# Filler matmuls on a shared zero tile that keep TensorE busy through the thin stretches of several phases

A Trainium2 kernel in raw Bass, reviewed for correctness before it was run.

## The reference

~~~python
import jax, jax.numpy as jnp
from jax import lax
import numpy as np
D_MODEL = 1024
BATCH = 1
SEQ = 2048
DEPTH = 2
N_META = 16
BLOCK = 128
ROPE_THETA = 10000.0
NORM_EPS = 1e-6
NEG_INF = -1e30
A_HEADS = 16
A_KV_HEADS = 2
A_HEAD_DIM = D_MODEL // A_HEADS
A_GROUP = A_HEADS // A_KV_HEADS
A_WINDOW = 128
A_Q_W = A_HEADS * A_HEAD_DIM
A_KV_W = A_KV_HEADS * A_HEAD_DIM
A_QKV = A_Q_W + 2 * A_KV_W
B_HEADS = 16
B_NOPE = 64
B_ROPE = 32
B_V = 64
B_Q_RANK = D_MODEL // 4
B_KV_RANK = D_MODEL // 8
B_IN = B_Q_RANK + B_KV_RANK + B_ROPE
N_GROUPS = 4
EXPERTS_PER_GROUP = 8
N_EXPERTS = N_GROUPS * EXPERTS_PER_GROUP
TOP_K = 2
D_EXPERT = D_MODEL // 4
MOE_BLOCK = 128
N_A_LAYERS = (DEPTH + 1) // 2
N_B_LAYERS = DEPTH // 2
kernel_name = "hybrid_swa_sink_mla_hier_moe_meta"
def rms_norm(x, g):
    xf = x.astype(jnp.float32)
    y = xf * lax.rsqrt(jnp.mean(xf * xf, axis=-1, keepdims=True) + NORM_EPS)
    return (y * g.astype(jnp.float32)).astype(x.dtype)
def rope_tables(length, dim):
    inv_freq = 1.0 / (ROPE_THETA ** (jnp.arange(0, dim, 2, dtype=jnp.float32) / dim))
    ang = jnp.arange(length, dtype=jnp.float32)[:, None] * inv_freq[None, :]
    return jnp.cos(ang), jnp.sin(ang)
def apply_rope(x, cos, sin):
    half = x.shape[-1] // 2
    xf = x.astype(jnp.float32)
    x1, x2 = xf[..., :half], xf[..., half:]
    return jnp.concatenate([x1 * cos - x2 * sin, x2 * cos + x1 * sin], axis=-1).astype(x.dtype)
def sink_softmax(s, sink):
    m = jnp.maximum(jnp.max(s, axis=-1, keepdims=True), sink)
    p = jnp.exp(s - m)
    return p / (jnp.sum(p, axis=-1, keepdims=True) + jnp.exp(sink - m))
def swa_sink_attention(h, w_qkv, b_qkv, sinks, w_o, b_o):
    B, L, _ = h.shape
    n_blk = (L - N_META) // BLOCK
    qkv = h @ w_qkv + b_qkv
    q = qkv[..., :A_Q_W].reshape(B, L, A_KV_HEADS, A_GROUP, A_HEAD_DIM)
    k = qkv[..., A_Q_W:A_Q_W + A_KV_W].reshape(B, L, A_KV_HEADS, A_HEAD_DIM)
    v = qkv[..., A_Q_W + A_KV_W:].reshape(B, L, A_KV_HEADS, A_HEAD_DIM)
    cos, sin = rope_tables(L, A_HEAD_DIM)
    q = apply_rope(q, cos[:, None, None], sin[:, None, None]) * (A_HEAD_DIM ** -0.5)
    k = apply_rope(k, cos[:, None], sin[:, None])
    sink = sinks.astype(jnp.float32).reshape(A_KV_HEADS, A_GROUP, 1, 1)
    qm, km, vm = q[:, :N_META], k[:, :N_META], v[:, :N_META]
    causal_m = jnp.tril(jnp.ones((N_META, N_META), dtype=bool))
    s_m = jnp.einsum('bqkgd,bskd->bkgqs', qm, km).astype(jnp.float32)
    p_m = sink_softmax(jnp.where(causal_m, s_m, NEG_INF), sink).astype(v.dtype)
    o_m = jnp.einsum('bkgqs,bskd->bqkgd', p_m, vm).reshape(B, N_META, A_Q_W)
    qr = q[:, N_META:].reshape(B, n_blk, BLOCK, A_KV_HEADS, A_GROUP, A_HEAD_DIM)
    kr = k[:, N_META:].reshape(B, n_blk, BLOCK, A_KV_HEADS, A_HEAD_DIM)
    vr = v[:, N_META:].reshape(B, n_blk, BLOCK, A_KV_HEADS, A_HEAD_DIM)
    def band(t, t_meta):
        prev = jnp.concatenate([jnp.zeros_like(t[:, :1]), t[:, :-1]], axis=1)
        meta = jnp.broadcast_to(t_meta[:, None], (B, n_blk) + t_meta.shape[1:])
        return jnp.concatenate([meta, prev, t], axis=2)
    kb, vb = band(kr, km), band(vr, vm)
    i = jnp.arange(BLOCK)[:, None]
    j = jnp.arange(BLOCK)[None, :]
    blk = jnp.arange(n_blk)[:, None, None]
    prev_ok = ((BLOCK + i - j) < A_WINDOW)[None] & (blk > 0)
    cur_ok = ((j <= i) & ((i - j) < A_WINDOW))[None]
    mask = jnp.concatenate([
        jnp.ones((n_blk, BLOCK, N_META), dtype=bool),
        jnp.broadcast_to(prev_ok, (n_blk, BLOCK, BLOCK)),
        jnp.broadcast_to(cur_ok, (n_blk, BLOCK, BLOCK))], axis=-1)
    s = jnp.einsum('bnqkgd,bnskd->bnkgqs', qr, kb).astype(jnp.float32)
    p = sink_softmax(jnp.where(mask[:, None, None], s, NEG_INF), sink).astype(v.dtype)
    o_r = jnp.einsum('bnkgqs,bnskd->bnqkgd', p, vb).reshape(B, n_blk * BLOCK, A_Q_W)
    o = jnp.concatenate([o_m, o_r], axis=1)
    return o @ w_o + b_o
def mla_attention(h, w_in, q_norm, kv_norm, w_uq, w_ukv, w_o):
    B, L, _ = h.shape
    n_blk = (L - N_META) // BLOCK
    c = h @ w_in
    c_q = c[..., :B_Q_RANK]
    c_kv = c[..., B_Q_RANK:B_Q_RANK + B_KV_RANK]
    k_pe = c[..., B_Q_RANK + B_KV_RANK:]
    q = (rms_norm(c_q, q_norm) @ w_uq).reshape(B, L, B_HEADS, B_NOPE + B_ROPE)
    kv = (rms_norm(c_kv, kv_norm) @ w_ukv).reshape(B, L, B_HEADS, B_NOPE + B_V)
    q_nope, q_pe = q[..., :B_NOPE], q[..., B_NOPE:]
    k_nope, v = kv[..., :B_NOPE], kv[..., B_NOPE:]
    cos, sin = rope_tables(L, B_ROPE)
    scale = (B_NOPE + B_ROPE) ** -0.5
    q_nope = q_nope * scale
    q_pe = apply_rope(q_pe, cos[:, None], sin[:, None]) * scale
    k_pe = apply_rope(k_pe, cos, sin)
    causal_m = jnp.tril(jnp.ones((N_META, N_META), dtype=bool))
    s_m = (jnp.einsum('bqhd,bshd->bhqs', q_nope[:, :N_META], k_nope[:, :N_META])
           + jnp.einsum('bqhd,bsd->bhqs', q_pe[:, :N_META], k_pe[:, :N_META])).astype(jnp.float32)
    p_m = jax.nn.softmax(jnp.where(causal_m, s_m, NEG_INF), axis=-1).astype(v.dtype)
    o_m = jnp.einsum('bhqs,bshd->bqhd', p_m, v[:, :N_META]).reshape(B, N_META, B_HEADS * B_V)
    qn_blocks = q_nope[:, N_META:].reshape(B, n_blk, BLOCK, B_HEADS, B_NOPE).transpose(1, 0, 2, 3, 4)
    qp_blocks = q_pe[:, N_META:].reshape(B, n_blk, BLOCK, B_HEADS, B_ROPE).transpose(1, 0, 2, 3, 4)
    k_pos = jnp.arange(L)
    def attend_block(args):
        qn, qp, b = args
        q_pos = N_META + b * BLOCK + jnp.arange(BLOCK)
        s = (jnp.einsum('bqhd,bshd->bhqs', qn, k_nope)
             + jnp.einsum('bqhd,bsd->bhqs', qp, k_pe)).astype(jnp.float32)
        s = jnp.where(k_pos[None, :] <= q_pos[:, None], s, NEG_INF)
        p = jax.nn.softmax(s, axis=-1).astype(v.dtype)
        return jnp.einsum('bhqs,bshd->bqhd', p, v)
    o_r = lax.map(attend_block, (qn_blocks, qp_blocks, jnp.arange(n_blk)))
    o_r = o_r.transpose(1, 0, 2, 3, 4).reshape(B, n_blk * BLOCK, B_HEADS * B_V)
    o = jnp.concatenate([o_m, o_r], axis=1)
    return o @ w_o
def hierarchical_moe(h, w_group, b_group, w_router, b_router, w_gate, w_up, w_down):
    B, L, D = h.shape
    T = B * L
    x = h.reshape(T, D)
    g_prob = jax.nn.softmax((x @ w_group).astype(jnp.float32) + b_group.astype(jnp.float32), axis=-1)
    g_p, g_idx = lax.top_k(g_prob, 1)
    e_logits = ((x @ w_router).astype(jnp.float32) + b_router.astype(jnp.float32)).reshape(T, N_GROUPS, EXPERTS_PER_GROUP)
    e_logits = jnp.take_along_axis(e_logits, g_idx[:, :, None], axis=1)[:, 0]
    e_prob = jax.nn.softmax(e_logits, axis=-1)
    e_p, e_idx = lax.top_k(e_prob, TOP_K)
    weights = g_p * e_p / jnp.sum(e_p, axis=-1, keepdims=True)
    expert_ids = g_idx * EXPERTS_PER_GROUP + e_idx
    n_slots = T * TOP_K
    slot_expert = expert_ids.reshape(-1)
    slot_token = jnp.repeat(jnp.arange(T), TOP_K)
    slot_weight = weights.reshape(-1)
    order = jnp.argsort(slot_expert)
    se, st, sw = slot_expert[order], slot_token[order], slot_weight[order]
    counts = jnp.bincount(slot_expert, length=N_EXPERTS)
    starts = jnp.cumsum(counts) - counts
    padded = (counts + MOE_BLOCK - 1) // MOE_BLOCK * MOE_BLOCK
    pends = jnp.cumsum(padded)
    pstarts = pends - padded
    dest = pstarts[se] + jnp.arange(n_slots) - starts[se]
    n_blocks = -(-(n_slots + N_EXPERTS * (MOE_BLOCK - 1)) // MOE_BLOCK)
    buf = jnp.zeros((n_blocks * MOE_BLOCK, D), x.dtype).at[dest].set(x[st])
    block_expert = jnp.minimum(jnp.searchsorted(pends, jnp.arange(n_blocks) * MOE_BLOCK, side='right'), N_EXPERTS - 1)
    def expert_block(args):
        xb, e = args
        return (jax.nn.silu(xb @ w_gate[e]) * (xb @ w_up[e])) @ w_down[e]
    y_buf = lax.map(expert_block, (buf.reshape(n_blocks, MOE_BLOCK, D), block_expert)).reshape(-1, D)
    y = jax.ops.segment_sum(y_buf[dest] * sw[:, None].astype(y_buf.dtype), st, num_segments=T)
    return y.reshape(B, L, D)
def setup_inputs(seed: int = 0) -> dict:
    key = jax.random.key(seed)
    ks = iter(jax.random.split(key, 32))
    f32 = jnp.float32
    def nrm(shape):
        return jax.random.normal(next(ks), shape, f32)
    def dense(shape, fan_in):
        return nrm(shape) * (fan_in ** -0.5)
    def gain(shape):
        return 1.0 + 0.02 * nrm(shape)
    return {
        "x": nrm((BATCH, SEQ, D_MODEL)),
        "meta_tokens": nrm((N_META, D_MODEL)),
        "attn_norm": gain((DEPTH, D_MODEL)),
        "ffn_norm": gain((DEPTH, D_MODEL)),
        "final_norm": gain((D_MODEL,)),
        "a_w_qkv": dense((N_A_LAYERS, D_MODEL, A_QKV), D_MODEL),
        "a_b_qkv": 0.02 * nrm((N_A_LAYERS, A_QKV)),
        "a_sinks": 0.5 * nrm((N_A_LAYERS, A_HEADS)),
        "a_w_o": dense((N_A_LAYERS, A_Q_W, D_MODEL), A_Q_W),
        "a_b_o": 0.02 * nrm((N_A_LAYERS, D_MODEL)),
        "b_w_in": dense((N_B_LAYERS, D_MODEL, B_IN), D_MODEL),
        "b_q_norm": gain((N_B_LAYERS, B_Q_RANK)),
        "b_kv_norm": gain((N_B_LAYERS, B_KV_RANK)),
        "b_w_uq": dense((N_B_LAYERS, B_Q_RANK, B_HEADS * (B_NOPE + B_ROPE)), B_Q_RANK),
        "b_w_ukv": dense((N_B_LAYERS, B_KV_RANK, B_HEADS * (B_NOPE + B_V)), B_KV_RANK),
        "b_w_o": dense((N_B_LAYERS, B_HEADS * B_V, D_MODEL), B_HEADS * B_V),
        "moe_w_group": dense((DEPTH, D_MODEL, N_GROUPS), D_MODEL),
        "moe_b_group": 0.01 * nrm((DEPTH, N_GROUPS)),
        "moe_w_router": dense((DEPTH, D_MODEL, N_EXPERTS), D_MODEL),
        "moe_b_router": 0.01 * nrm((DEPTH, N_EXPERTS)),
        "moe_w_gate": dense((DEPTH, N_EXPERTS, D_MODEL, D_EXPERT), D_MODEL),
        "moe_w_up": dense((DEPTH, N_EXPERTS, D_MODEL, D_EXPERT), D_MODEL),
        "moe_w_down": dense((DEPTH, N_EXPERTS, D_EXPERT, D_MODEL), D_EXPERT),
    }
def reference(x, meta_tokens, attn_norm, ffn_norm, final_norm,
              a_w_qkv, a_b_qkv, a_sinks, a_w_o, a_b_o,
              b_w_in, b_q_norm, b_kv_norm, b_w_uq, b_w_ukv, b_w_o,
              moe_w_group, moe_b_group, moe_w_router, moe_b_router,
              moe_w_gate, moe_w_up, moe_w_down):
    B = x.shape[0]
    meta = jnp.broadcast_to(meta_tokens[None].astype(x.dtype), (B, N_META, D_MODEL))
    h = jnp.concatenate([meta, x], axis=1)
    for i in range(DEPTH):
        hn = rms_norm(h, attn_norm[i])
        if i % 2 == 0:
            j = i // 2
            mix = swa_sink_attention(hn, a_w_qkv[j], a_b_qkv[j], a_sinks[j], a_w_o[j], a_b_o[j])
        else:
            j = i // 2
            mix = mla_attention(hn, b_w_in[j], b_q_norm[j], b_kv_norm[j], b_w_uq[j], b_w_ukv[j], b_w_o[j])
        h = h + mix
        h = h + hierarchical_moe(rms_norm(h, ffn_norm[i]), moe_w_group[i], moe_b_group[i],
                                 moe_w_router[i], moe_b_router[i],
                                 moe_w_gate[i], moe_w_up[i], moe_w_down[i])
    return rms_norm(h, final_norm)[:, N_META:]
_drawn_inputs = setup_inputs
def setup_inputs(seed=0):
    import zlib
    import numpy as np
    out = dict(_drawn_inputs(seed))
    spreads = {}
    factors = {'final_norm': 2.877,
     'a_sinks': 6.854,
     'b_q_norm': 5.696,
     'b_kv_norm': 6.176,
     'moe_b_group': 3.599}
    for name, (base, spread) in spreads.items():
        noise = np.random.default_rng([zlib.crc32(name.encode()), seed]).standard_normal(out[name].shape)
        drawn = base * np.exp(spread * noise) if base else spread * noise
        out[name] = __import__('jax').numpy.asarray(drawn.astype(out[name].dtype))
    for name, factor in factors.items():
        out[name] = (out[name] * factor).astype(out[name].dtype)
    return out
~~~

## The kernel before

This version passed the check below.

Parts that the change does not touch are left out, as marked.

~~~python
import math
from contextlib import ExitStack
import concourse.bass as bass
import numpy as np
from concourse import mybir
F32 = mybir.dt.float32
F32R = mybir.dt.float32r
BF16 = mybir.dt.bfloat16
I32 = mybir.dt.int32
U32 = mybir.dt.uint32
ALU = mybir.AluOpType
ACT = mybir.ActivationFunctionType
AX = mybir.AxisListType
P = 128
D = 1024
DC = D // P
SEQ = 2048
META = 16
NT = 1 + SEQ // P
ROWS = NT * P
EPS = 1e-6
MASKED = -1e30
HEADS, HD = 16, 64
QW, KVW = HEADS * HD, 2 * HD
QKV = QW + 2 * KVW
BAND = META + 2 * P
A_SCALE = HD ** -0.5
QR, KVR, ROPE = D // 4, D // 8, 32
B_IN = QR + KVR + ROPE
QD = HD + ROPE
B_SCALE = QD ** -0.5
KEYS = META + SEQ
GROUPS, PER, EXPERTS = 4, 8, 32
FE = D // 4
FC = FE // P
CAP = 160
OVER = -(-(KEYS - CAP) // P)
STRIDE = CAP + OVER * P
SLOTS = EXPERTS * STRIDE + 2 * P
TC = [(0, P), (P, CAP - P)]
BEYOND = 2 * KEYS // P
# ... lines 42 to 80 left out
class Space:
# ... lines 82 to 87 left out
    def sb(self, name, shape, dt=F32):
        return self.ctx.enter_context(self.nc.sbuf_tensor(f"{self.tag}_{name}", shape, dt))
    def ps(self, name, shape, dt=F32):
        return self.ctx.enter_context(self.nc.psum_tensor(f"{self.tag}_{name}", shape, dt))
    def sem(self, name):
        self.taken.append(self.nc.alloc_semaphore(f"{self.tag}_{name}"))
        return self.taken[-1]
    def sems(self, name, k):
        return [self.sem(f"{name}{i}") for i in range(k)]
def rows(t, i):
    if i.turn is None:
        return t[i.c * P:(i.c + 1) * P, :]
    return t[0:t.shape[0] // P * P, :].rearrange("(t p) d -> t p d", p=P)[bass.ds(i.n, 1), :, :].rearrange("a p d -> (a p) d")
def tile_at(i):
    return slice(i.c, i.c + 1) if i.turn is None else bass.ds(i.n, 1)
def bcast(vec, n):
    return vec.rearrange("(a n) -> a n", a=1).to_broadcast([P, n])
def attention_a(nc, io, dram, keep):
    with ExitStack() as ctx:
        s = Space(nc, ctx, "aa")
        PAIRS = HEADS // 2
        NP = NT * PAIRS
        NH = NP // 4
        B = 32
        WIDE = B + 2 * P
        NBLK = WIDE // B
        PAD = B - META
        GW = [512, 512, QKV - 1024]
        w_hi, w_lo = s.sb("w_hi", [P, DC, QKV], F32R), s.sb("w_lo", [P, DC, QKV], F32R)
        lent = keep["wg"][:, :, :, :].rearrange("p e c f -> p (e c f)")
# ... lines 118 to 152 left out
        NS = 5
        staged = [work[:, QKV * k:QKV * k + QKV] for k in range(NS)]
        PRJ = s.ps("PRJ", [P, 512])
        FL = s.ps("FL", [P, 512])
        S = s.ps("S", [P, 2, 512])
        O = s.ps("O", [P, 4, 512])
# ... lines 159 to 189 left out
        NCONST = 3
        BEGIN, END = -3, NT + 1
# ... lines 192 to 199 left out
        with nc.Block() as block:
            @block.sync
            def _(sp):
# ... lines 203 to 217 left out
                def store(n):
                    sp.wait_ge(o_ready, n + 1)
                    sp.dma_start(dram["oT"][P * n:P * n + P, :], oT[:, n % 2, :]).then_inc(o_out[n % 2], 16)
                def write_v(n):
# ... lines 222 to 259 left out
                                at = QW // 2 * g + HD * c
                                sp.dma_start(raw_wo[HD * g:HD * g + HD, c, :], io["a_w_o"][0, at:at + HD, :]).then_inc(keep["wo_in"][c], 16)
                        sp.wait_ge(o_out[0], 16)
                        sp.dma_start(raw_o, dram["oT"][0:P, :]).then_inc(keep["o_first"], 16)
                    if live(p - 1):
                        store(p - 1)
                for b in range(2):
                    sp.wait_ge(o_out[b], 16 * ((NT + 1 - b) // 2))
            @block.gpsimd
            def _(pool):
                nc.gpsimd.memset(x[:, 0, :], 0.0)
                nc.gpsimd.memset(vmeta[:, :], 0.0)
                nc.gpsimd.memset(half[:, :], -0.5)
                for part in (k_hi, k_lo):
                    nc.gpsimd.memset(part[:, 0, 0:META + P].bitcast(F32), 0.0)
                pool.drain().then_inc(zeroed, 1)
                pool.wait_ge(consts, 16 * NCONST)
                def norm(n):
                    pool.wait_ge(squared, n + 1)
                    if n >= 2:
                        pool.wait_ge(added, 3 * (n - 2) + 3)
                    pool.sem_inc(held, 1)
                    nc.gpsimd.tensor_scalar(rstd[:, n % 2:n % 2 + 1], ssq[:, n % 2:n % 2 + 1], 1.0 / D, EPS, ALU.mult, ALU.add)
                    pool.drain()
                    nc.gpsimd.tensor_tensor(rstd[:, n % 2:n % 2 + 1], rstd[:, n % 2:n % 2 + 1], half[:, :], ALU.pow).then_inc(rstd_ready, 1)
# ... lines 285 to 313 left out
                def scale(H):
                    pool.wait_ge(den_ready, H + 1)
                    heads, by = prob[:, H % 2, :, :, :].rearrange("p i g k -> p (i g) k"), rden[:, H % 2, :, :].rearrange("p i g -> p (i g)")
                    for c in range(2):
# ... lines 318 to 320 left out
                for p in range(BEGIN, END):
                    if p == -1:
                        pool.wait_ge(w_split, DC)
                        nc.gpsimd.memset(work[:, 0:2 * PAIRS * WIDE].rearrange("p (e k) -> p e k", k=WIDE)[:, :, 0:PAD], 0.0)
                        pool.drain()
                    if 0 <= 2 * p - 1 < NH:
                        scale(2 * p - 1)
                    if live(p + 2):
# ... lines 329 to 337 left out
            def _(act):
# ... lines 339 to 368 left out
                def keep_o(m):
# ... lines 370 to 372 left out
                    nc.scalar.copy(oT[:, m % 2, :].rearrange("p (h i c) -> p i h c", h=PAIRS, i=4),
                                   O[:, :, 0:256].rearrange("p i (h c) -> p i h c", h=PAIRS)).then_inc(o_ready, 1)
                def job(p, k):
                    if k in (0, 1) and live(p + 1):
# ... lines 377 to 413 left out
            def _(dve):
# ... lines 415 to 458 left out
                def denominators(H):
# ... lines 460 to 464 left out
                    dve.drain()
                    nc.vector.reciprocal(rden[:, H % 2, :, :].rearrange("p i g -> p (i g)"), den[:, H % 2, :]).then_inc(den_ready, 1)
                def turn(H, c):
                    m, at = H // 2, 4 * (H % 2) + 2 * c
# ... lines 469 to 508 left out
            def _(pe):
# ... lines 510 to 557 left out
                def score(q):
# ... lines 559 to 565 left out
                    elif q >= 1:
                        pe.wait_ge(masked, 2 * q)
                    if q == NP - PAIRS + 1:
                        pe.wait_ge(added, 3 * NT)
                        pe.wait_ge(qk_low, 3 * NT)
# ... lines 571 to 575 left out
                def attend(m, blocks):
# ... lines 577 to 581 left out
                    if blocks[0] == 0:
                        pe.wait_ge(turned, 4 * m + 4)
                        pe.wait_ge(v_in[m % 3], 64 * (m // 3 + 1))
                        if m >= 1:
                            pe.wait_ge(vm_in, 64)
                            pe.wait_ge(o_ready, m)
                        if m >= 2:
                            pe.wait_ge(v_in[(m - 1) % 3], 64 * ((m - 1) // 3 + 1))
                    last = None
                    for a in blocks:
# ... lines 592 to 594 left out
                        for i in range(4):
                            at = slice(B * i, B * i + B)
                            for g in range(2):
                                last = nc.tensor.matmul(O[HD * g:HD * g + HD, i, 0:256], of[at, HD * g:HD * g + HD],
                                                        pT[at, g, b, :, :].rearrange("p h c -> p (h c)"),
                                                        start=(a == 0), stop=(a == len(values) - 1), skip_group_check=True)
                        if a == len(values) - 1:
                            last.then_inc(attended, 1)
# ... lines 603 to 610 left out
                        flip_x(p + 3, k - 4)
                    if k in (3, 4) and live(p + 2):
                        project(p + 2, 2, range(4 * k - 12, 4 * k - 8))
                    if k in (3, 4, 5) and live(p - 1):
                        attend(p - 1, range((0, 2, 4)[k - 3], (2, 4, 9)[k - 3]))
                    if k in (6, 7) and live(p + 3):
                        project(p + 3, 0, range(4 * k - 24, 4 * k - 20))
                flip_x(0, 0)
                flip_x(0, 1)
                for q in range(PAIRS * BEGIN, PAIRS * END):
                    if 0 <= q < NP:
                        score(q)
                    job(*divmod(q, PAIRS))
def project_and_route(nc, io, dram, keep, layer):
    with ExitStack() as ctx:
        s = Space(nc, ctx, f"pr{layer}")
        first = layer == 0
        NL = GROUPS + EXPERTS
        skip = 0 if first else 1
        T = NT - skip
        loop_to = T - 1 - (T - 1 - 4) % 2
        def part(t):
            return t[P * skip:t.shape[0], :]
        if first:
            lent = keep["wg"][:, :, :, :].rearrange("p e c f -> p (e c f)")
# ... lines 636 to 687 left out
        PR = s.ps("PR", [P, 2, 512])
        TX = s.ps("TX", [P, 2, 512])
        LG = s.ps("LG", [P, 512])
        RK = s.ps("RK", [P, 512])
        consts = s.sem("consts")
        early = s.sem("early")
        NEARLY = 3 if first else 2
        w_in = s.sems("w_in", 4)
        w_high, w_split = s.sem("w_high"), s.sem("w_split")
        NCLEAR = 2 if first else 1
# ... lines 698 to 725 left out
        with nc.Block() as block:
# ... lines 727 to 998 left out
            def _(pe):
                def half(i, b):
                    pe.wait_ge(o_split, i.count(2, 2))
                    if i.after(1):
                        pe.wait_ge(h_ready, i.back(1).count(2, 1 + b))
                    for c in range(DC):
                        last = products(i, b, c)
                    last.then_inc(projected, 1)
                def products(i, b, c):
                    w = slice(512 * b, 512 * b + 512)
                    nc.tensor.matmul(PR[:, b, :], o_hi[:, i.slot, c, :], wo_hi[c][:, w], start=(c == 0), stop=False)
                    nc.tensor.matmul(PR[:, b, :], o_hi[:, i.slot, c, :], wo_lo[c][:, w], start=False, stop=False)
                    return nc.tensor.matmul(PR[:, b, :], o_lo[:, i.slot, c, :], wo_hi[c][:, w], start=False, stop=(c == DC - 1))
                pe.wait_ge(o_split, 2)
                for c in range(DC):
                    if first:
                        pe.wait_ge(w_split, c + 1)
                    for b in range(2):
                        last = products(At(None, 0), b, c)
                        if c == DC - 1:
                            last.then_inc(projected, 1)
                pe.wait_ge(early, 16 * NEARLY)
                def logit(j):
                    if j.turn is None and j.c == 0:
                        pe.wait_ge(consts, 16 * 5)
                    pe.wait_ge(copied_x, j.count(2, 2))
                    if j.after(1):
                        pe.wait_ge(emaxed, j.count(1, 0))
                    for c in range(DC):
                        last = nc.tensor.matmul(LG[:, 0:NL], xT[:, c, :], wr[:, c, :], start=(c == 0), stop=(c == DC - 1))
                    last.then_inc(scored, 1)
                def step(i):
# ... lines 1031 to 1046 left out
                    if k.live(T):
                        pe.wait_ge(chosen, k.count(1, 1))
                        if k.after(1):
                            pe.wait_ge(placed, k.count(1, 0))
                        nc.tensor.matmul(RK[:, 0:EXPERTS], tri[:, 0:P], both[:, k.slot, :], start=True, stop=True)
                        nc.tensor.matmul(RK[:, EXPERTS:2 * EXPERTS], tri[:, P:2 * P], both[:, k.slot, :], start=True, stop=True).then_inc(ranked, 1)
                    if i.live(T) and j.live(T):
                        logit(j)
# ... lines 1055 to 1062 left out
def experts(nc, io, dram, keep, layer):
    with ExitStack() as ctx:
        s = Space(nc, ctx, f"ex{layer}")
        REST = CAP - P
        QN = P // REST
        QD4 = D // QN
        N = EXPERTS + layer
# ... lines 1070 to 1095 left out
        T = s.ps("T", [P, 2, 512])
        G = s.ps("G", [P, 2, 512])
        U = s.ps("U", [P, 2, 512])
        Y = s.ps("Y", [P, 2, 512])
# ... lines 1100 to 1124 left out
        with nc.Block() as block:
            @block.sync
            def _(sp):
                extra = keep["extra"]
                def slots_of(e):
                    if e.after(4):
                        sp.wait_ge(listed, e.back(4).count(1, 1))
                    if e.turn is None and e.c == EXPERTS:
                        sp.wait_ge(beyond_listed, 1)
                        at = sp.value_load(extra[0:1, 1 + BEYOND:2 + BEYOND], min_val=0, max_val=EXPERTS * STRIDE)
                        sp.dma_start(slot[:, e.slot4, 0, :], dram["slot"][bass.ds(at, P), :]).then_inc(slot_in[e.slot4], 16)
                        sp.dma_start(slot[:, e.slot4, 1, :],
                                     dram["slot"][bass.ds(at + P, REST), :].unsqueeze(0).to_broadcast([QN, REST, 2])).then_inc(slot_in[e.slot4], 16)
                        return
                    sp.dma_start(slot[:, e.slot4, 0, :], pick(slots[:, 0:P, :], e)).then_inc(slot_in[e.slot4], 16)
                    rest = pick(slots[:, P:CAP, :], e).unsqueeze(0).to_broadcast([QN, REST, 2])
                    sp.dma_start(slot[:, e.slot4, 1, :], rest).then_inc(slot_in[e.slot4], 16)
                def weights_of(name, e):
                    w = io[name][layer]
# ... lines 1144 to 1247 left out
            def _(dve):
# ... lines 1249 to 1251 left out
                def find_sources(e):
                    dve.wait_ge(slot_in[e.slot4], (e.uses4 + 1) * 32)
                    if e.after(4):
                        dve.wait_ge(x_in[e.slot4], e.uses4 * 16)
# ... lines 1256 to 1330 left out
                    if g.live(N):
                        if g.after(4):
                            dve.wait_ge(y_out[g.slot4], g.uses4 * 32)
                        dve.wait_ge(downed, g.count(3, 2))
                        nc.vector.tensor_scalar(y[:, g.slot4, 512:D], Y[:, (1 + g.c) % 2, :], share[:, g.slot8, 0:1], None, ALU.mult).then_inc(y_dve, 1)
                    if f.live(N):
                        dve.wait_ge(d_high, f.count(1, 1))
                        low_part(wd_lo[:, f.slot, :, :].rearrange("p c f -> p (c f)"), wd[:, f.slot4, :, :].rearrange("p c f -> p (c f)"),
                                 wd_hi[:, f.slot, :, :].rearrange("p c f -> p (c f)")).then_inc(d_split, 1)
                over_steps(dve, 0, 2 + N, 12, EXPERTS - 4, step, unroll=8)
            @block.tensor
            def _(pe):
                pe.wait_ge(consts, 32)
                def step(e):
                    if e.live(N):
                        pe.wait_ge(x_in[e.slot4], (e.uses4 + 1) * 16)
                        for b in range(2):
                            if b == 0 and e.after(1):
                                pe.wait_ge(x_dve, e.count(1, 0))
                            if b == 1 and e.after(1):
                                pe.wait_ge(x_act, e.count(2, 0))
                            for c in range(4 * b, 4 * b + 4):
                                last = nc.tensor.transpose(T[:, (b + e.c) % 2, P * (c % 4):P * (c % 4) + P], x[:, e.slot4, P * c:P * c + P], ident[:, :])
                            last.then_inc(flipped, 1)
                    f = e.back(1)
                    if f.live(N):
                        pe.wait_ge(gu_in[f.slot4], (f.uses4 + 1) * 32)
                        pe.wait_ge(x_act, f.count(2, 2))
                        pe.wait_ge(x_dve, f.count(1, 1))
                        if f.after(2):
                            pe.wait_ge(h_ready, f.back(2).count(1, 1))
                        for w, out in ((wg, G), (wu, U)):
                            for k in range(FC):
                                for c in range(DC):
                                    last = nc.tensor.matmul(out[:, f.slot, CAP * k:CAP * k + CAP], w[:, f.slot4, c, P * k:P * k + P], xT[:, f.slot, c, :],
                                                            start=(c == 0), stop=(c == DC - 1))
                        last.then_inc(gated, 1)
                    if e.live(N):
# ... lines 1369 to 1374 left out
                    if g.live(N):
                        pe.wait_ge(d_split, g.count(1, 1))
                        pe.wait_ge(h_ready, g.count(1, 1))
                        for b in range(2):
                            if g.after(1):
                                pe.wait_ge(y_act if b else y_dve, g.count(2 if b else 1, 0))
                            for k in range(FC):
                                hi, lo = h_hi[:, g.slot, k, :], h_lo[:, g.slot, k, :]
                                w = slice(512 * b, 512 * b + 512)
                                to = Y[:, (b + g.c) % 2, :]
                                nc.tensor.matmul(to, hi, wd_hi[:, g.slot, k, w], start=(k == 0), stop=False)
                                nc.tensor.matmul(to, hi, wd_lo[:, g.slot, k, w], start=False, stop=False)
                                last = nc.tensor.matmul(to, lo, wd_hi[:, g.slot, k, w], start=False, stop=(k == FC - 1))
                            last.then_inc(downed, 1)
                        pe.wait_ge(y_act, g.count(2, 1))
# ... lines 1390 to 1395 left out
def project_b(nc, io, dram, keep):
    with ExitStack() as ctx:
# ... lines 1398 to 1429 left out
        B = s.ps("B", [P, 8, 512])
# ... lines 1431 to 1461 left out
        with nc.Block() as block:
            @block.sync
            def _(sp):
                def load(i):
                    if i.after(2):
                        sp.wait_ge(xn_ready, i.back(2).count(1, 1))
                    sp.dma_start(h[:, i.slot, :], rows(dram["h"], i)).then_inc(h_in[i.slot], 16)
                    if i.after(4):
                        sp.wait_ge(roped, i.back(4).count(1, 1))
# ... lines 1471 to 1479 left out
                def step(i):
                    j = i.back(2)
                    if j.live():
# ... lines 1483 to 1501 left out
                        for to, at, end in pieces:
                            sp.dma_start(to, values[at:end]).then_inc(v_out[j.slot], 16)
                    k = i.back(3)
                    if k.live():
# ... lines 1506 to 1564 left out
            def _(act):
# ... lines 1566 to 1576 left out
                def step(i):
# ... lines 1578 to 1595 left out
                    if h_next.live():
                        act.wait_ge(h_in[h_next.slot], (h_next.uses + 1) * 16)
                        nc.scalar.activation(hsq[:, :], h[:, h_next.slot, :], ACT.Square, accum_out=ssq[:, h_next.slot:h_next.slot + 1])
                        act.drain().then_inc(squared, 1)
# ... lines 1600 to 1625 left out
            def _(dve):
                dve.wait_ge(keep["gain_in"], 16)
                def normalise(i):
                    dve.wait_ge(h_in[i.slot], (i.uses + 1) * 16)
                    dve.wait_ge(rstd_ready, i.count(1, 1))
                    if i.after(1):
# ... lines 1632 to 1688 left out
                        nc.vector.scalar_tensor_tensor(out=cn[:, i.slot, 0:QR], in0=c[:, i.slot, 0:QR], scalar=crstd[:, i.slot, 0:1],
                                                       in1=gq[:, :], op0=ALU.mult, op1=ALU.mult)
                        nc.vector.scalar_tensor_tensor(out=cn[:, i.slot, QR:QR + KVR], in0=c[:, i.slot, QR:QR + KVR], scalar=crstd[:, i.slot, 1:2],
                                                       in1=gkv[:, :], op0=ALU.mult, op1=ALU.mult)
                        dve.drain().then_inc(cn_ready, 1)
                    if j.live():
                        dve.wait_ge(qp, j.count(3, 2))
                        nc.vector.tensor_copy(q[:, j.slot, 512:D], B[:, 1, :]).then_inc(q_dve, 1)
                lower_win()
                over_steps(dve, -1, 2 + NT, 4, NT - 1, step, unroll=4)
            @block.tensor
            def _(pe):
                pe.wait_ge(ident_in, 16)
                def three(to, hi, lo, w_hi, w_lo, first, end):
                    nc.tensor.matmul(to, hi, w_hi, start=first, stop=False)
                    nc.tensor.matmul(to, hi, w_lo, start=False, stop=False)
                    return nc.tensor.matmul(to, lo, w_hi, start=False, stop=end)
                def step(i):
                    j, k = i.back(1), i.back(2)
                    if i.live():
                        pe.wait_ge(xn_ready, i.count(1, 1))
                        for b in range(2):
                            if i.after(2):
                                pe.wait_ge(q_dve if b else q_act, k.count(1 if b else 2, 1))
                            for cc in range(4 * b, 4 * b + 4):
                                last = nc.tensor.transpose(B[:, b, P * (cc % 4):P * (cc % 4) + P], xn[:, P * cc:P * cc + P], ident[:, :])
                            last.then_inc(flipped, 1)
                    if j.live():
# ... lines 1717 to 1719 left out
                        for b in range(2):
                            if j.after(2):
                                pe.wait_ge(qT_dve if b else qT_act, j.back(2).count(2, 1))
                            for cc in range(4):
                                at = P * (4 * b + cc)
                                last = nc.tensor.matmul(B[:, 4 + b, P * cc:P * cc + P], wuk[:, at:at + P], ckT[:, :], start=True, stop=True)
                            last.then_inc(kp, 1)
                        pe.wait_ge(c_low, j.count(1, 1))
                        for b in range(2):
                            if j.after(2):
                                pe.wait_ge(qT_dve if b else qT_act, j.back(2).count(2, 2))
                            w = slice(512 * b, 512 * b + 512)
                            three(B[:, 6 + b, :], cT_hi[:, 2, :], cT_lo[:, 2, :], wuv_hi[:, w], wuv_lo[:, w], True, True).then_inc(vp, 1)
                    if i.live():
                        if i.turn is None and i.c == 0:
# ... lines 1735 to 1750 left out
                                last = nc.tensor.transpose(B[0:QD, 4 + a, P * hh:P * hh + P], q[:, k.slot, QD * n:QD * n + QD], ident[:, :])
                            last.then_inc(qflipped, 1)
                    if j.live():
                        for b in range(3):
                            if i.live():
                                pe.wait_ge(c_ready if b == 2 else x_low, i.count(1, 1) if b == 2 else i.count(2, 1 + b))
                            else:
                                pe.wait_ge(q_dve if b == 1 else q_act, j.back(1).count(1, 1) if b == 1 else j.back(1).count(2, 1 + b // 2))
                            for cc in range(2):
                                w = slice(512 * b, 512 * b + 512)
                                last = three(B[:, b, :], cT_hi[:, cc, :], cT_lo[:, cc, :], wuq_hi[:, cc, w], wuq_lo[:, cc, w], cc == 0, cc == 1)
                            last.then_inc(qp, 1)
                    if i.live():
                        pe.wait_ge(cn_ready, i.count(1, 1))
                        pe.wait_ge(kpe_ready, i.count(1, 1))
                        if i.after(1):
                            pe.wait_ge(c_low, j.count(1, 1))
                        for cc in range(3):
                            nc.tensor.transpose(B[:, 3, P * cc:P * cc + P], cn[:, i.slot, P * cc:P * cc + P], ident[:, :])
                        nc.tensor.transpose(B[0:ROPE, 3, 3 * P:4 * P], kpe[:, i.slot, :], ident[:, :]).then_inc(cflipped, 1)
                over_steps(pe, 0, 2 + NT, 4, NT - 1, step, unroll=4)
def attention_b(nc, io, dram, keep, first):
    PAIRS = HEADS // 2
    CK = 4
    NG = (NT - 1) // 4
    RING = 6
# ... lines 1777 to 1785 left out
    NU = len(units)
    PU = NU // PAIRS
# ... lines 1788 to 1813 left out
    with ExitStack() as ctx:
# ... lines 1815 to 1837 left out
        S = s.ps("S", [P, 2, 512])
        O = s.ps("O", [P, 2, 512])
        W = s.ps("W", [P, 2, 2, 512])
# ... lines 1841 to 1860 left out
        FROM = PU * (PAIRS - 1) + 6
# ... lines 1862 to 1890 left out
        with nc.Block() as block:
            @block.sync
            def _(sp):
# ... lines 1894 to 1936 left out
                for U in range(-1, NU + 8):
# ... lines 1938 to 1945 left out
                    for kind, p, *at in work[U]:
# ... lines 1947 to 1952 left out
                        if kind == "divide":
                            g = at[0]
                            sp.wait_ge(o_ready, NG * p + g + 1)
                            sp.dma_start(oT[:, 4 * g + 1:4 * g + 5, P * p:P * p + P],
                                         o[:, g % 2, :].rearrange("r (n t) -> r n t", t=P)).then_inc(o_out[g % 2], 16)
# ... lines 1958 to 1960 left out
            def _(pool):
# ... lines 1962 to 1975 left out
                def add(U):
# ... lines 1977 to 1980 left out
                    if U == opens[p, g]:
                        if NG * p + g >= 2:
                            before = (p, g - 2) if g >= 2 else (p - 1, g + 2)
                            pool.wait_ge(filled, index[("divide", *before)] + 1)
                        nc.gpsimd.tensor_copy(to, pT[:, U % RING, :, 0:n]).then_inc(added, 1)
                    else:
                        nc.gpsimd.tensor_tensor(to, to, pT[:, U % RING, :, 0:n], ALU.add).then_inc(added, 1)
                    pool.drain()
                for i in range(4):
# ... lines 1990 to 2030 left out
            def _(dve):
# ... lines 2032 to 2061 left out
                def divide(j, p, g):
                    G = NG * p + g
# ... lines 2064 to 2068 left out
                    dve.drain()
                    nc.vector.tensor_tensor(o[:, g % 2, :], O[:, g % 2, :], den[:, g % 2, :], ALU.mult).then_inc(o_ready, 1)
                for U in range(-1, NU + 8):
                    for job in work[U]:
# ... lines 2073 to 2075 left out
                        if kind == "reduce":
                            reduce(*at)
                        if kind == "shift":
                            shift(index[job], *at)
                        if kind == "divide":
                            divide(index[job], *at)
                    c, odd = divmod(U - FROM - 1, 2)
                    if odd == 0 and 0 <= c < DC:
                        dve.wait_ge(wo_high, c + 1)
                        nc.vector.tensor_tensor(keep["wo_lo"][c], raw[:, c % 2, :], keep["wo_hi"][c].bitcast(F32), ALU.subtract).then_inc(wo_low, 1)
            @block.tensor
            def _(pe):
                pe.wait_ge(cleared, 1)
                def score(U):
                    p, g, b = units[U]
                    n, kb, tri = width(U), keys(U), masked(U)
                    at = P * (4 * g + 5) - n
                    if U == opens[1, 0]:
                        pe.wait_ge(cleared, 2)
                    if U == opens[p, g]:
                        pe.wait_ge(low, 16 * p + 4 * (g + 1))
                        if near(p, g):
                            pe.wait_ge(shifted, g + 1)
                        else:
                            pe.wait_ge(moved[g], 32 * moves(p, g))
                    diagonal = b >= 4 * g
                    for h in range(2):
                        to, qs = S[:, h, 0:n], slice(at, at + n)
                        if U >= 1:
                            pe.wait_ge(exped, 2 * U + h - 1)
                        nc.tensor.matmul(to, k_hi[p % 2][0:QD + 1, h, kb], q_hi[p % 2][0:QD + 1, h, qs], start=True, stop=False)
                        nc.tensor.matmul(to, k_hi[p % 2][0:QD, h, kb], q_lo[p % 2][0:QD, h, qs], start=False, stop=False)
                        last = nc.tensor.matmul(to, k_lo[p % 2][0:QD, h, kb], q_hi[p % 2][0:QD, h, qs], start=False, stop=not diagonal)
                        if diagonal:
                            last = nc.tensor.matmul(S[:, h, 0:tri.stop - tri.start], identb[:, :], maskT[:, tri], start=False, stop=True)
                        last.then_inc(scored, 1)
                def room(j):
                    if j >= 2:
                        pe.wait_ge(emptied, j - 1)
                def scan(j, p, g, t, c):
# ... lines 2116 to 2118 left out
                    for h in range(2):
                        last = nc.tensor.matmul(W[:, j % 2, h, 0:n], q_hi[p % 2][0:QD, h, P * t:P * t + P], k_hi[p % 2][0:QD, h, lo:lo + n],
                                                start=True, stop=True)
                    last.then_inc(filled, 1)
                def shift(j, p, g):
# ... lines 2124 to 2135 left out
                def divide(j, p, g):
                    G = NG * p + g
                    pe.wait_ge(added, closes[p, g] + 1)
                    room(j)
                    for h in range(2):
                        last = nc.tensor.matmul(W[HD * h:HD * h + HD, j % 2, 0, :], ones[:, :], acc[:, G % 2, h, :], start=True, stop=True)
                    last.then_inc(filled, 1)
                def attend(U):
# ... lines 2144 to 2146 left out
                    if U == opens[p, g]:
                        pe.wait_ge(v_in[p % 2], 64 * (p // 2 + 1))
                        if G >= 2:
                            pe.wait_ge(o_ready, G - 1)
                    for h in range(2):
                        last = nc.tensor.matmul(O[HD * h:HD * h + HD, G % 2, 512 - n:512], values(U, h), pT[:, U % RING, h, 0:n],
# ... lines 2153 to 2184 left out
def expert_block(nc, io, dram, layer, e, start):
    with ExitStack() as ctx:
# ... lines 2187 to 2198 left out
        T = s.ps("T", [P, 2, 512])
        G = s.ps("G", [P, 512])
        U = s.ps("U", [P, 512])
        Y = s.ps("Y", [P, 2, 512])
# ... lines 2203 to 2208 left out
        with nc.Block() as block:
            @block.sync
            def _(sp):
                sp.dma_start(slot[:, :], dram["slot"][bass.ds(start, P), :]).then_inc(slot_in, 16)
                sp.dma_start(ident[:, :], io["ident"]).then_inc(ident_in, 16)
                for w, name in ((wg, "moe_w_gate"), (wu, "moe_w_up")):
# ... lines 2215 to 2219 left out
            def _(pool):
                pool.wait_ge(slot_in, 16)
                pool.indirect_dma_start(x[:, :], None, dram["xn"], bass.IndirectOffsetOnAxis(ap=slot[:, 0:1], axis=0)).then_inc(x_in, 16)
                pool.wait_ge(y_ready, 2)
# ... lines 2224 to 2237 left out
            def _(dve):
                dve.wait_ge(slot_in, 16)
                nc.vector.tensor_copy(share[:, :], slot[:, 1:2].bitcast(F32))
                dve.drain().then_inc(shared, 1)
# ... lines 2242 to 2269 left out
def finish(nc, io, dram, out):
    with ExitStack() as ctx:
        s = Space(nc, ctx, "fi")
        NB = NT - 1
# ... lines 2274 to 2287 left out
        with nc.Block() as block:
            @block.sync
            def _(sp):
                for t in range(NB):
                    sp.dma_start(h[:, t, :], dram["h"][P * (t + 1):P * (t + 2), :]).then_inc(h_in[t], 16)
                    if t == 0:
                        sp.dma_start(gain[:, :], bcast(io["final_norm"], D)).then_inc(consts, 16)
# ... lines 2295 to 2310 left out
            def _(act):
                for t in range(NB):
                    act.wait_ge(h_in[t], 16)
                    nc.scalar.activation(hsq[:, :], h[:, t, :], ACT.Square, accum_out=ssq[:, t:t + 1])
                    act.drain().then_inc(squared, 1)
# ... lines 2316 to 2324 left out
def program(nc, io, out):
    dram = {}
    def scratch(name, shape, dt=F32):
        dram[name] = nc.dram_tensor(f"scratch_{name}", shape, dt, kind="Internal").ap()
# ... lines 2329 to 2331 left out
    scratch("xn", (ROWS + P, D))
    scratch("slot", (SLOTS, 2), I32)
    scratch("qT", (HEADS, QD, ROWS))
    scratch("kT", (HEADS, HD, KEYS))
    scratch("kpeT", (ROPE, KEYS))
    scratch("v", (HEADS, P, NT, HD))
    with ExitStack() as ctx:
        s = Space(nc, ctx, "keep")
        keep = {"weights": s.sb("weights", [P, NT, 2]), "counts": s.sb("counts", [P, EXPERTS + 1]),
                "extra": s.sb("extra", [P, 2 + 2 * BEYOND], I32), "bias_in": s.sem("bias_in"), "wo_in": s.sems("wo_in", 4), "o_first": s.sem("o_first"),
                "win_in": s.sems("win_in", 2), "wuq_in": s.sem("wuq_in"), "gain_in": s.sem("gain_in")}
        keep["wg"] = s.sb("wg", [P, 4, DC, FE])
        attention_a(nc, io, dram, keep)
        project_and_route(nc, io, dram, keep, 0)
        experts(nc, io, dram, keep, 0)
        experts_beyond(nc, io, dram, keep, 0)
        project_b(nc, io, dram, keep)
        with ExitStack() as inner:
            first = {k: inner.enter_context(nc.sbuf_tensor(f"first_{k}", [P, 2, n], F32R))
                     for k, n in (("q_hi", ROWS), ("k_hi", KEYS), ("q_lo", ROWS), ("k_lo", KEYS))}
            for part in ("hi", "lo"):
                flat = [first[f"{t}_{part}"][:, :, :].rearrange("p h n -> p (h n)") for t in "qk"]
                keep[f"wo_{part}"] = [flat[c // 4][:, D * (c % 4):D * (c % 4) + D] for c in range(DC)]
            attention_b(nc, io, dram, keep, first)
            project_and_route(nc, io, dram, keep, 1)
# ... lines 2357 to 2359 left out
INPUTS = ["x", "meta_tokens", "attn_norm", "ffn_norm", "final_norm", "a_w_qkv", "a_b_qkv", "a_sinks", "a_w_o", "a_b_o",
          "b_w_in", "b_q_norm", "b_kv_norm", "b_w_uq", "b_w_ukv", "b_w_o", "moe_w_group", "moe_b_group",
          "moe_w_router", "moe_b_router", "moe_w_gate", "moe_w_up", "moe_w_down"]
def shape_constants():
    pos = np.zeros((NT, P), np.float32)
    pos[0, :META] = np.arange(META)
    pos[1:] = META + np.arange(SEQ).reshape(NT - 1, P)
# ... lines 2367 to 2377 left out
    pad = (np.arange(ROWS) >= META) & (np.arange(ROWS) < P)
    info = np.zeros((ROWS, 5), np.float32)
    info[:, 0] = 1 - pad
    info[:, 1] = np.where(pad, EXPERTS * STRIDE + np.arange(ROWS) % P, 0)
    info[:, 2] = np.where(pad, EXPERTS * STRIDE + P + np.arange(ROWS) % P, 0)
    info[:, 3] = info[:, 4] = np.arange(ROWS)
    return {
# ... lines 2385 to 2388 left out
        "mask_a": mask.reshape(3 * P, BAND),
        "mask_b": np.concatenate([np.zeros((P, 512 - P)), np.where(k <= q, 0, MASKED)], axis=1).astype(np.float32),
        "mask_bT": np.concatenate([np.where(q <= k, 0, MASKED), np.where((q >= P - META) & (q - (P - META) <= k), 0, MASKED)[:, 0:META]], axis=1).astype(bf),
        "ones_tri": np.concatenate([(q < k).astype(np.float32), np.ones((P, P), np.float32)], axis=1).astype(bf),
        "quarter": (np.arange(P, dtype=np.float32) // (CAP - P)).astype(np.float32).reshape(P, 1),
        "iota": np.tile(np.arange(EXPERTS, dtype=np.float32), (P, 1)),
        "base": np.tile(np.arange(EXPERTS, dtype=np.float32) * STRIDE, (P, 1)),
        "info": info.reshape(NT, P, 5).transpose(1, 0, 2).reshape(P, 5 * NT),
    }
def kernel(**inputs):
# ... lines 2399 to 2411 left out
    io = {k[3:]: nc.dram_tensor(k, a.shape, mybir.dt.from_np(a.dtype), kind="ExternalInput").ap() for k, a in arrays.items()}
    out = nc.dram_tensor("out", (1, SEQ, D), F32, kind="ExternalOutput").ap()
# ... lines 2414 to 2417 left out
~~~

## The change

The change aims to keep TensorE's clock ungated where it would otherwise sit idle: at the start of the projection, expert and second-attention phases, and through the last tile of the first attention. A helper `idle_products` multiplies a small bf16 zero tile by itself into PSUM columns whose contents nobody needs. The tile lives in `keep`, is cleared once by GpSimd in `attention_a`, and is reused by later phases. Waits on `o_ready`, `den_ready`, `slot_in` and `h_in` place the fillers at the intended moments.

~~~diff
--- before.py
+++ after.py
@@ -101,8 +101,11 @@
 def tile_at(i):
     return slice(i.c, i.c + 1) if i.turn is None else bass.ds(i.n, 1)
 def bcast(vec, n):
     return vec.rearrange("(a n) -> a n", a=1).to_broadcast([P, n])
+def idle_products(nc, keep, to, n):
+    for _ in range(n):
+        nc.tensor.matmul(to, keep["zeros"][:, 0:P], keep["zeros"][:, :], start=True, stop=True, skip_group_check=True)
 def attention_a(nc, io, dram, keep):
     with ExitStack() as ctx:
         s = Space(nc, ctx, "aa")
         PAIRS = HEADS // 2
@@ -268,8 +271,9 @@
             @block.gpsimd
             def _(pool):
                 nc.gpsimd.memset(x[:, 0, :], 0.0)
                 nc.gpsimd.memset(vmeta[:, :], 0.0)
+                nc.gpsimd.memset(keep["zeros"][:, :], 0.0)
                 nc.gpsimd.memset(half[:, :], -0.5)
                 for part in (k_hi, k_lo):
                     nc.gpsimd.memset(part[:, 0, 0:META + P].bitcast(F32), 0.0)
                 pool.drain().then_inc(zeroed, 1)
@@ -619,8 +623,16 @@
                 flip_x(0, 1)
                 for q in range(PAIRS * BEGIN, PAIRS * END):
                     if 0 <= q < NP:
                         score(q)
+                    if q == NP - PAIRS:
+                        pe.wait_ge(o_ready, NT - 2)
+                    if NP - PAIRS <= q < NP:
+                        idle_products(nc, keep, O[:, 3, 256:512], 8 if q % PAIRS in (3, 4, 5) else 12)
+                    if q == NP + 3:
+                        pe.wait_ge(o_ready, NT - 1)
+                        pe.wait_ge(den_ready, NH)
+                        idle_products(nc, keep, O[:, 3, 256:512], 24)
                     job(*divmod(q, PAIRS))
 def project_and_route(nc, io, dram, keep, layer):
     with ExitStack() as ctx:
         s = Space(nc, ctx, f"pr{layer}")
@@ -1008,8 +1020,9 @@
                     w = slice(512 * b, 512 * b + 512)
                     nc.tensor.matmul(PR[:, b, :], o_hi[:, i.slot, c, :], wo_hi[c][:, w], start=(c == 0), stop=False)
                     nc.tensor.matmul(PR[:, b, :], o_hi[:, i.slot, c, :], wo_lo[c][:, w], start=False, stop=False)
                     return nc.tensor.matmul(PR[:, b, :], o_lo[:, i.slot, c, :], wo_hi[c][:, w], start=False, stop=(c == DC - 1))
+                idle_products(nc, keep, LG[:, 0:256], 17 if first else 40)
                 pe.wait_ge(o_split, 2)
                 for c in range(DC):
                     if first:
                         pe.wait_ge(w_split, c + 1)
@@ -1339,8 +1352,10 @@
                                  wd_hi[:, f.slot, :, :].rearrange("p c f -> p (c f)")).then_inc(d_split, 1)
                 over_steps(dve, 0, 2 + N, 12, EXPERTS - 4, step, unroll=8)
             @block.tensor
             def _(pe):
+                pe.wait_ge(slot_in[0], 32)
+                idle_products(nc, keep, Y[:, 0, 0:256], 40)
                 pe.wait_ge(consts, 32)
                 def step(e):
                     if e.live(N):
                         pe.wait_ge(x_in[e.slot4], (e.uses4 + 1) * 16)
@@ -1352,8 +1367,10 @@
                             for c in range(4 * b, 4 * b + 4):
                                 last = nc.tensor.transpose(T[:, (b + e.c) % 2, P * (c % 4):P * (c % 4) + P], x[:, e.slot4, P * c:P * c + P], ident[:, :])
                             last.then_inc(flipped, 1)
                     f = e.back(1)
+                    if f.turn is None and f.c == 0:
+                        idle_products(nc, keep, Y[:, 0, 0:256], 40)
                     if f.live(N):
                         pe.wait_ge(gu_in[f.slot4], (f.uses4 + 1) * 32)
                         pe.wait_ge(x_act, f.count(2, 2))
                         pe.wait_ge(x_dve, f.count(1, 1))
@@ -1697,8 +1714,10 @@
                 lower_win()
                 over_steps(dve, -1, 2 + NT, 4, NT - 1, step, unroll=4)
             @block.tensor
             def _(pe):
+                pe.wait_ge(h_in[0], 16)
+                idle_products(nc, keep, B[:, 7, 0:256], 17)
                 pe.wait_ge(ident_in, 16)
                 def three(to, hi, lo, w_hi, w_lo, first, end):
                     nc.tensor.matmul(to, hi, w_hi, start=first, stop=False)
                     nc.tensor.matmul(to, hi, w_lo, start=False, stop=False)
@@ -1759,8 +1778,10 @@
                             for cc in range(2):
                                 w = slice(512 * b, 512 * b + 512)
                                 last = three(B[:, b, :], cT_hi[:, cc, :], cT_lo[:, cc, :], wuq_hi[:, cc, w], wuq_lo[:, cc, w], cc == 0, cc == 1)
                             last.then_inc(qp, 1)
+                    if i.turn is None and i.c == 0:
+                        idle_products(nc, keep, B[:, 7, 0:256], 30)
                     if i.live():
                         pe.wait_ge(cn_ready, i.count(1, 1))
                         pe.wait_ge(kpe_ready, i.count(1, 1))
                         if i.after(1):
@@ -2084,8 +2105,9 @@
                         dve.wait_ge(wo_high, c + 1)
                         nc.vector.tensor_tensor(keep["wo_lo"][c], raw[:, c % 2, :], keep["wo_hi"][c].bitcast(F32), ALU.subtract).then_inc(wo_low, 1)
             @block.tensor
             def _(pe):
+                idle_products(nc, keep, O[:, 0, 0:256], 44)
                 pe.wait_ge(cleared, 1)
                 def score(U):
                     p, g, b = units[U]
                     n, kb, tri = width(U), keys(U), masked(U)
@@ -2340,8 +2362,9 @@
         keep = {"weights": s.sb("weights", [P, NT, 2]), "counts": s.sb("counts", [P, EXPERTS + 1]),
                 "extra": s.sb("extra", [P, 2 + 2 * BEYOND], I32), "bias_in": s.sem("bias_in"), "wo_in": s.sems("wo_in", 4), "o_first": s.sem("o_first"),
                 "win_in": s.sems("win_in", 2), "wuq_in": s.sem("wuq_in"), "gain_in": s.sem("gain_in")}
         keep["wg"] = s.sb("wg", [P, 4, DC, FE])
+        keep["zeros"] = s.sb("zeros", [P, 2 * P], BF16)
         attention_a(nc, io, dram, keep)
         project_and_route(nc, io, dram, keep, 0)
         experts(nc, io, dram, keep, 0)
         experts_beyond(nc, io, dram, keep, 0)
~~~

## The check

The check is the build for the chip, then a run in the instruction-level simulator with its race detector on. The run must end, and the outputs must be finite and agree with the reference within bounds. The ways it can end:

A. it passes
B. a data race: two accesses to the same memory (SBUF, PSUM or DRAM) that nothing orders, a PSUM bank conflict among them
C. a semaphore race: a wait that different increments can meet, or an increment or clear that is not ordered with a wait and can change what the wait sees
D. deadlock or hang: instructions wait on each other for ever, whether the build finds the cycle, the simulator stops, or the run times out
E. NaN or inf turns up in an output or on the way
F. wrong values: finite, but they differ from the reference by more than the check allows
G. a read of memory that was never written or still holds another tile's data, or an access out of bounds
H. the build refuses the kernel: no space, an operand or instruction that the hardware rules do not allow, or a check of the builder such as low-precision accumulation
I. the chip stops the program with an error

## The review, before the run

**Least trust: the fillers in `attention_a`, aimed at `O[:, 3, 256:512]`.** `attend` writes only columns 0:256 of each `O` bank and `keep_o` reads only those, so the filler's bytes are disjoint. Its bank is shared.

**Bank 3 against ScalarE.** With `NP = NT * PAIRS`, the condition `NP - PAIRS <= q < NP` is p = 16, k = 0..7.
- `pe.wait_ge(o_ready, NT - 2)` = 15 covers `keep_o(0..14)`, so k = 0..2 is safe.
- At k = 3, 4, 5 the job runs `attend(15, ...)`, and its last matmul increments `attended`. That releases `keep_o(15)`, where ScalarE reads `O[:, :, 0:256]` across all four banks.
- At k = 6 and 7 the PE issues `score(q)` and then 12 fillers into bank 3.
- The only wait visible there is on `masked`, which concerns an earlier score. Nothing visible connects it to `keep_o(15)`.
- `pe.wait_ge(o_ready, NT - 1)` comes only at q = NP + 3.

So a TensorE write and a ScalarE read meet in one bank and the same quadrants with no order. The Trainium skill's PSUM page calls this a collision even at disjoint columns. Before the change, `attend` waited on `o_ready` before touching `O` again.

**Bank 3 against its own accumulation.** Each filler has `start=True`. By the same page, that clears the written-bits of the whole 2 KiB bank over the written quadrants, here all 128 partitions.
- `attend(15)` is split as blocks 0–1, 2–3 and 4–8, with `start=(a == 0)`. The 8 fillers at k = 4 and at k = 5 fall between the parts.
- For i = 3, block 2 then overwrites blocks 0–1, and block 4 overwrites blocks 2–3.
- If block 0 holds the meta keys, queries 96..127 of that tile lose them. If blocks 1–3 held the first 96 keys of the previous tile, they would be masked for those rows anyway. Under any order, only three of the nine blocks are fully masked for these queries, so four lost blocks must include real mass.
- `skip_group_check=True` silences the check that would object.

This is a second fault. It would show as finite wrong values at the final comparison, after a race report.

**q = NP + 3.** `o_ready >= NT - 1` = 16 covers `keep_o(15)`. The fillers precede `attend(16, 0..1)`, whose first block restarts the bank. `den_ready >= NH` is the full count, one increment per H. Safe unless a denominator needs this attend, and none visibly does.

**Zero tile.** The memset precedes `pool.drain().then_inc(zeroed, 1)`. PE's first use is late in `attention_a`, behind chains through Pool's later work. Other phases run in later blocks. No uninitialised read.

**`project_and_route`.** `LG` is untouched until `logit`, which opens with `start=(c == 0)`. PE is the only user at that point. Safe.

**`experts`.** `slot_in[0] >= 32` equals the two 16-increments of e = 0; the next use of slot 0 is gated by `listed`. The second filler runs at e = 1, before any down product (`g` lags by two), so `Y[:, 0]` has no reader. Safe.

**`project_b`.** `h_in[0] >= 16` is the first load; the reload waits on `xn_ready`. Bank 7 is first used for `j` or `k`, which are not live at i = 0. Safe.

**`attention_b`.** 44 fillers go into fresh `O[:, 0]` before any attend. The opening accumulation should reset the bits, though its start flag is not visible. Safe on what is shown.

**Shapes and space.** A [128,128] stationary and [128,256] moving bf16 tile into 256 fp32 columns is legal and fits one bank. The tile costs 512 bytes per partition. The full allocation is not visible, so a small risk of no space remains.

**Deadlock.** The early `o_ready` wait is one `attend(15)` would make three steps later. Its producers need only work already issued.

Chances: A 0.14, B 0.45, C 0.01, D 0.03, E 0.01, F 0.32, G 0.01, H 0.03, I 0.00.

Forecast: B

## The result

The version failed with a data race.

~~~text
PsumBankConflict: PSUM bank conflict (core 0): Activation READ(aa_O) and the earlier PE WRITE(aa_O) both use PSUM bank 7, partitions 0-31, and nothing orders them: the earlier instruction is PE instruction #3475 and engine Activation is only synchronized with PE instructions through #3457. Two engines may not access one 2048-byte PSUM bank within the same 32-partition quadrant at the same time, reads included and whether or not their bytes overlap (here partitions 0-127 on PE and 0-127 on Activation): the bank is one single-ported RAM per partition and the hardware does not arbitrate. On trn2 the NEFF runs to completion and NRT reports TRAINIUM_NC_ERROR_TYPE_PSUM_COLLISION (NRT_EXEC_COMPLETED_WITH_ERR, code 1004), a colliding read can return corrupted data and a colliding Activation or DVE write is mostly dropped; measured for every pairing of a PE write, an Activation read or write and a DVE read or write in one block, clean across quadrants and across banks. Order the two with a semaphore wait, or put them on different banks. (neuron-cc's scheduler fences such pairs, in a pass concourse does not run; Tile serializes the accesses to each PSUM bank.)
Prior Instruction I-7460 :  PE Matmult out=[dt.float32@aa_O_set+1792:[[2048, 128], [1, 256]]] in=[dt.bfloat16@keep_zeros_set:[[256, 128], [1, 256]], dt.bfloat16@keep_zeros_set:[[256, 128], [1, 128]]] start_tensor_calc=True stop_tensor_calc=True tile_size=(128, 128) tile_position=(0, 0) 
Current Instruction I-1986 : ACT TensorCopy wait:S[aa_o_out1]>=112 out=[dt.float32@keep_wg_set+6912:[[8192, 128], [32, 4], [128, 8], [1, 32]]] in=[dt.float32@aa_O_set:[[2048, 128], [512, 4], [1, 256]]]  update:S[aa_o_ready]++1
~~~

## The repair

A later version passed the same check. Against the failing version:

~~~diff
--- before.py
+++ after.py
@@ -620,20 +620,20 @@
                     if k in (6, 7) and live(p + 3):
                         project(p + 3, 0, range(4 * k - 24, 4 * k - 20))
                 flip_x(0, 0)
                 flip_x(0, 1)
                 for q in range(PAIRS * BEGIN, PAIRS * END):
                     if 0 <= q < NP:
                         score(q)
                     if q == NP - PAIRS:
                         pe.wait_ge(o_ready, NT - 2)
-                    if NP - PAIRS <= q < NP:
-                        idle_products(nc, keep, O[:, 3, 256:512], 8 if q % PAIRS in (3, 4, 5) else 12)
+                    if NP - PAIRS <= q <= NP - PAIRS + 3:
+                        idle_products(nc, keep, O[:, 3, 256:512], 12)
                     if q == NP + 3:
                         pe.wait_ge(o_ready, NT - 1)
                         pe.wait_ge(den_ready, NH)
                         idle_products(nc, keep, O[:, 3, 256:512], 24)
                     job(*divmod(q, PAIRS))
 def project_and_route(nc, io, dram, keep, layer):
     with ExitStack() as ctx:
         s = Space(nc, ctx, f"pr{layer}")
         first = layer == 0
~~~

## Why

**The fault.** `idle_products(nc, keep, O[:, 3, 256:512], 8 if q % PAIRS in (3, 4, 5) else 12)` runs under `if NP - PAIRS <= q < NP:`. With NT = 17 and PAIRS = 8, NP is 136. The condition therefore covers q = 128..135, which is p = 16, k = 0..7.

**The bank.** PRJ and FL take one bank each and S takes two, so O occupies banks 4 to 7 and `O[:, 3, ...]` is bank 7. The filler starts at element 3 * 512 + 256 = 1792, which matches `aa_O_set+1792` in the message. `keep_o` reads `O[:, :, 0:256]`, so in bank 7 it reads elements 1536..1791. The bytes are disjoint but the bank and the partitions are shared.

**The tile.** The ScalarE read waits for `S[aa_o_out1]>=112`. Odd tiles use the second half of `oT`, and 112 / 16 = 7 earlier stores are those of tiles 1, 3, ..., 13. The read is therefore `keep_o(15)`.

**The order of events.**
- At q = 128, `pe.wait_ge(o_ready, NT - 2)` waits for 15, so `keep_o(0..14)` is done.
- At p = 16, k = 3, 4, 5 the job runs `attend(p - 1, ...)`, which is tile 15. Its last matmul increments `attended`. The wait in `keep_o` is left out above, but this is the only signal printed that the tile is complete.
- Fillers up to k = 5 precede that last matmul in PE program order, so a wait on it also covers them.
- At k = 6 and k = 7 PE issues 12 more fillers each. Nothing makes ScalarE wait for them, and nothing makes them wait for `o_ready` to reach 16.
- `pe.wait_ge(o_ready, NT - 1)` comes only at q = NP + 3.

This agrees with the message: ScalarE is synchronized through PE instruction #3457 and the conflicting filler is #3475. Which of the two trips holds #3475 cannot be counted, because part of `score` is left out.

**The repair.** The new condition `NP - PAIRS <= q <= NP - PAIRS + 3` keeps only k = 0..3. Each filler runs before `job` in its trip, so the last of them precedes `attend(15, range(0, 2))`. All of them lie after `keep_o(14)` and, in PE order, before the matmul that completes tile 15. Dropping k = 6 and 7 removes the reported conflict. This cures it: the unordered pair no longer exists.

**What the other edits do.** Dropping k = 4 and 5 does not concern the race. Those fillers fell between the parts of one accumulation in bank 7, and each has `start=True`. By the Trainium skill's PSUM page that clears the written-bits of the whole bank over the quadrants written, so the next `attend` matmul into bank 7 (i = 3), which has `start=False`, overwrites the earlier partial sum. The repair removes this hazard too. The count at k = 3 going from 8 to 12 has no part in the fault. The 24 fillers at q = NP + 3 and those in the other phases stay unchanged and passed with the repair.

**Not settled.** The run ended at the bank conflict, so the effect of the k = 4 and 5 fillers on the output was not run. Whether the repaired version runs faster than the original is not shown.

## On a chip

Yes, whenever the two accesses overlap in time: the Trainium skill's PSUM page states that a TensorE write and a ScalarE read in one bank and quadrant raise `PSUM_COLLISION` even at disjoint columns, that the run completes with status 1004, and that colliding reads mostly get wrong data. By the same page the fillers at k = 4 and 5 would clear the written-bits of an open accumulation, which gives wrong sums with no error. Neither was run on a chip here.

## The review in hindsight

The review named the fault and the letter. The deciding step was to separate the bytes from the bank ("the filler's bytes are disjoint. Its bank is shared") and then go trip by trip. That showed that the fillers at k = 6 and 7 come after the matmul that releases `keep_o(15)`, while the next wait on `o_ready` stands at q = NP + 3. The message confirms that read, through the wait of 112 on `aa_o_out1`.

It also found the fillers between the three parts of `attend(15)` and the clearing of written-bits they cause. The run stopped before that could show, but the repair removes those trips as well. The phases it closed as safe kept their fillers in the version that passed.

## What to carry to other kernels

When filler work is aimed at unused columns of a live PSUM tile, check ownership by bank and quadrant, not by bytes: every read or write of that bank and quadrant by another engine needs an order against every filler, before and after. Walk the trips of the filler's range against the trip that completes the tile and the trip that waits for its evacuation. A filler with `start=True` must also never fall between the first and last matmul of an accumulation in the same bank and quadrants, because it clears the written-bits for all of them.
